# A change to a kernel

A Trainium2 kernel in raw Bass. Each change is traced through the code before it is run; then its result is given, and at the end why.

## The inputs

From the reference program:

~~~python
D_MODEL = 1024
BATCH = 1
SEQ = 128
DEPTH = 2
DEC_BATCH = 1
DEC_SEQ = 256
PAST_LEN = 128
GRID_W = 64
N_EVEN = (DEPTH + 1) // 2
N_ODD = DEPTH // 2
NORM_EPS = 1e-6
ROPE_BASE = 10000.0
HA = 4
DKA = 128
DVA = 128
GLA_CHUNK = 16
HB = 4
DKB = 128
DVB = 128
MLSTM_CHUNK = 64
HQ_C = 8
HKV_C = 2
G_C = HQ_C // HKV_C
HD_C = 64
WINDOW = 128
BAND_BLOCK = 128
H_D = 8
D_CQ = 384
D_C = 256
NOPE = 64
ROPE = 32
VD = 64
Q_BLOCK = 128
D_FF = -(-8 * D_MODEL // (3 * 256)) * 256
MIX_EVEN = HA * DVA + HB * DVB
MIX_ODD = HQ_C * HD_C + H_D * VD
EVEN_SPLITS = (HA * DKA, HA * DKA, HA * DKA, HA * DVA, HA * DVA, HB * DKB, HB * DKB, HB * DVB, HB * DVB, 4 * HB)
ODD_SPLITS = (HQ_C * HD_C, HKV_C * HD_C, HKV_C * HD_C, D_CQ, D_C, ROPE)
P_EVEN = sum(EVEN_SPLITS)
P_ODD = sum(ODD_SPLITS)
F32 = jnp.float32
kernel_name = 'hybrid_diffusion_prefix_trunk_step'
~~~

The reference program's inputs, by name, type and shape:

~~~text
x_prompt: float32 [1, 128, 1024]
x_sample: float32 [1, 256, 1024]
state_hgrn: float32 [1, 1, 2, 4, 128, 128]
state_mlstm_c: float32 [1, 1, 2, 4, 128, 128]
state_mlstm_n: float32 [1, 1, 2, 4, 128]
state_mlstm_m: float32 [1, 1, 2, 4]
cache_swa_k: float32 [1, 1, 128, 2, 64]
cache_swa_v: float32 [1, 1, 128, 2, 64]
cache_mla_ckv: float32 [1, 1, 128, 256]
cache_mla_krope: float32 [1, 1, 128, 32]
c: float32 [1, 1024]
c_ctx: float32 [1024]
w_in_even: float32 [1, 1024, 4624]
hgrn_lower_bounds: float32 [2, 2, 512]
hgrn_norm_g: float32 [1, 128]
mlstm_gate_bias: float32 [1, 4, 4]
mlstm_norm_g: float32 [1, 128]
w_out_even: float32 [1, 1024, 1024]
w_in_odd: float32 [1, 1024, 1440]
swa_sink: float32 [1, 8]
mla_q_norm_g: float32 [1, 384]
mla_w_uq: float32 [1, 384, 768]
mla_kv_norm_g: float32 [1, 256]
mla_w_uk: float32 [1, 256, 512]
mla_w_uv: float32 [1, 256, 512]
w_out_odd: float32 [1, 1024, 1024]
ada_w: float32 [2, 1024, 6144]
ada_b: float32 [2, 6144]
norm1_g: float32 [2, 1024]
norm2_g: float32 [2, 1024]
ffn_w1: float32 [2, 1024, 2816]
ffn_w3: float32 [2, 1024, 2816]
ffn_w2: float32 [2, 2816, 1024]
final_norm_g: float32 [1024]
~~~

## The kernel

This version passes the check below. Parts that the changes do not touch are left out, as marked.

~~~python
from contextlib import ExitStack
import numpy as np
import concourse.bass as bass
from concourse import mybir
F32 = mybir.dt.float32
F32R = mybir.dt.float32r
I32 = mybir.dt.int32
ALU = mybir.AluOpType
ACT = mybir.ActivationFunctionType
AX = mybir.AxisListType
P = 128
D = 1024
DT = D // P
TC = 128
TL = 256
T = TC + TL
NCH = T // P
H = 4
FF = 2816
FT = FF // P
WE = 4624
WO = 1440
EPS = 1e-6
HS = 8
TK = T + P
BIG = 1e30
TURN_LAG, VALUE_LAG = 2, 3
PR = TURN_LAG + 1
LEVELS = [0, 1, 2, 4, 8, 16, 32, 64]
ROWS = {}
# ... lines 31 to 36 left out
NROWS = _n
CONSTS = {}
# ... lines 39 to 45 left out
NCONST = _n
def shape_constants():
    out = np.zeros((P, NCONST), np.float32)
    def put(name, value):
        a, k = CONSTS[name]
        out[:value.shape[0], a:a + k] = value.reshape(value.shape[0], k)
# ... lines 52 to 55 left out
    for name, d, n in (("swa", 64, 2), ("mla", 32, 4)):
# ... lines 57 to 69 left out
        put(name + "_cos", np.tile(cos, (n, 1)))
        put(name + "_sin", np.tile(sin, (n, 1)))
# ... lines 72 to 76 left out
    put("tri_b", (s >= t).astype(np.float32))
    put("big_f", np.where(s > t, BIG, 0).astype(np.float32))
    put("big_b", np.where(s < t, BIG, 0).astype(np.float32))
    put("band0", np.where(t > s, -BIG, 0).astype(np.float32))
    put("band1", np.where(t < s, -BIG, 0).astype(np.float32))
    rep = np.zeros((P, P), np.float32)
    rep[96:] = np.tile(np.eye(32, dtype=np.float32), (1, 4))
    put("rep", rep)
    return out
ADA_PLACES = {"start": 4, "norm0": 1, "hgrn_norm": 3, "mlstm": 6, "mlstm_norm": 1, "norm1": 1, "norm2": 1,
              "projections": 1, "attention": 5, "norm3": 1}
assert sum(ADA_PLACES.values()) == 24
def ada_pairs(place):
    at = 0
    for name, n in ADA_PLACES.items():
        if name == place:
            return range(at, at + n)
        at += n
    raise KeyError(place)
def plan_units():
    units = []
    add = lambda name, n, kt, cols, first=0: units.extend((name, first + i, kt, cols) for i in range(n))
    def ada(place):
        units.extend((f"ada{p // 12}", 2 * (p % 12) + i, DT, 256) for p in ada_pairs(place) for i in range(2))
    ada("start")
    add("in0", 1, DT, 256)
    ada("norm0")
    add("in0", 6, DT, 256, 1)
    add("gates", 1, DT, 16)
    add("in0", 11, DT, 256, 7)
    add("out0", 2, DT, 256)
    for place in ("hgrn_norm", "mlstm", "mlstm_norm"):
        ada(place)
    add("out0", 2, DT, 256, 2)
    add("up0", 2, DT, 256)
    ada("norm1")
    add("up0", FT - 2, DT, 256, 2)
    add("down0", 16, 11, 128)
    add("in1", 2, DT, 256)
    ada("norm2")
    add("in1", 3, DT, 256, 2)
    add("in1", 1, DT, 160, 5)
    add("uq", 2, 3, 384)
    ada("projections")
    add("uk", 2, 2, 256)
    add("uv", 2, 2, 256)
    add("out1", 2, DT, 256)
# ... lines 124 to 130 left out
def build(nc, I, O):
    units = plan_units()
    RAW, SPLIT = 3, 2
    number = {(n, i): u for u, (n, i, _, _) in enumerate(units)}
# ... lines 135 to 139 left out
    with ctx:
        def sb(name, shape, dt=F32):
            return ctx.enter_context(nc.sbuf_tensor(name, shape, dt))
        def sem(name):
            return ctx.enter_context(nc.semaphore(name))
        X = sb("X", [P, DT, T])
        h_hi = sb("h_hi", [P, DT, T], F32R)
        h_lo = sb("h_lo", [P, DT, T], F32R)
        raw = [sb(f"raw{i}", [P, 2048]) for i in range(RAW)]
# ... lines 149 to 152 left out
        ada_b_col = sb("ada_b_col", [P, 96])
        cond = sb("cond", [P, DT, 2])
        ada_row = sb("ada_row", [2, 2, 512])
        mod = sb("mod", [P, 2, 48, 2])
# ... lines 157 to 170 left out
        def overlay(tensors):
            with ExitStack() as phase:
                return [phase.enter_context(nc.sbuf_tensor(n, s, dt)) for n, s, dt in tensors]
        xtok, vec_rows, ada_rows = overlay([
            ("xtok", [P, NCH, D], F32), ("vec_rows", [P, P], F32), ("ada_rows", [96, P], F32)])
        HB = [P, H, T]
# ... lines 177 to 180 left out
        (qc, kT, vt, cqf, ckvf, cq_hi, cq_lo, ckv_hi, ckv_lo, kr4, qn, qr, kn, vm, krr, rt, pr, pT,
         cin_k, cin_c, cin_r, out_k, out_c, out_r, st) = overlay([
            ("qc", [P, 4, T], F32), ("kT", [P, TK], F32), ("vt", [P, 4, P], F32), ("cqf", [P, 3, T], F32),
            ("ckvf", [P, 2, T], F32), ("cq_hi", [P, 3, T], F32R), ("cq_lo", [P, 3, T], F32R),
            ("ckv_hi", [P, 2, TK], F32R), ("ckv_lo", [P, 2, TK], F32R), ("kr4", [P, TK], F32),
            ("qn", [P, 4, T], F32), ("qr", [P, 2, T], F32), ("kn", [P, 4, TK], F32), ("vm", [P, 4, 512], F32),
            ("krr", [P, T], F32), ("rt", [P, 2, TL], F32), ("pr", [P, PR, 512], F32), ("pT", [P, 2, 512], F32),
            ("cin_k", [P, P], F32), ("cin_c", [P, 256], F32), ("cin_r", [P, 4, 32], F32),
            ("out_k", [P, P], F32), ("out_c", [P, 256], F32), ("out_r", [P, 32], F32), ("st", [P, PR, 5, 4], F32)])
        u_hi, u_lo, sa, uf = overlay([
            ("u_hi", [P, FT, T], F32R), ("u_lo", [P, FT, T], F32R), ("sa", [P, 2, T], F32), ("uf", [P, 2, T], F32)])
        def cst(name):
            a, k = CONSTS[name]
            return const[:, a:a + k]
        ident, ones = cst("ident"), cst("ones")
        flat = lambda t: t[:].rearrange("p a b -> p (a b)")
        kt4 = [flat(kf)[:, 0:512], flat(kf)[:, 512:1024], flat(kf)[:, 1024:1536], flat(q)[:, 1024:1536]]
        ob = kb
        S1 = flat(q)[:, 0:1024].rearrange("p (d h v) -> p d h v", d=2, h=H)
        Sout = flat(PX)[:, 0:1024].rearrange("p (d h v) -> p d h v", d=2, h=H)
# ... lines 201 to 207 left out
        G = gates[:, 0:48].rearrange("p (c j) -> p c j", c=NCH)
        LF = gates[:, 64:88].rearrange("p (c d h) -> p c d h", c=NCH, d=2)
        LE = gates[:, 96:120].rearrange("p (c d h) -> p c d h", c=NCH, d=2)
        GB = gates[:, 128:176].rearrange("p (c k h) -> p c k h", c=NCH, k=4)
        m_out = gates[0:4, 176:178]
        n_out = flat(SI)[0:1, 512:1536].rearrange("p (d h k) -> p d h k", d=2, h=H)
        QK = flat(kf)[:, 0:1280].rearrange("p (b n) -> p b n", b=2)
# ... lines 215 to 222 left out
        bank = [ctx.enter_context(nc.psum_tensor(f"bank{i}", [P, 512], F32)) for i in range(8)]
        class Ring:
            def __init__(self, name, banks):
                self.name, self.banks, self.n, self.at = name, banks, len(banks), {}
                self.done = sem(name + "_filled")
                self.free = [sem(f"{name}{b}_read") for b in banks]
            def fill(self, pe, key):
                m = self.at[key] = len(self.at)
                if m >= self.n:
                    pe.wait_ge(self.free[m % self.n], m // self.n)
                return bank[self.banks[m % self.n]]
            def filled(self, eng, key):
                eng.wait_ge(self.done, self.at[key] + 1)
                return bank[self.banks[self.at[key] % self.n]]
            def read(self, key):
                return self.free[self.at[key] % self.n]
            def was_read(self, eng, key):
                eng.wait_ge(self.read(key), self.at[key] // self.n + 1)
        dense = Ring("dense", [0, 1, 2])
        adas = Ring("ada", [3])
        misc = Ring("misc", [5, 6, 7])
        pvs = Ring("pv", [4])
        STAT = bank[4]
        S = {}
        def signal(*names):
            for n in names:
                S[n] = sem(n)
        signal("raw_in0", "raw_in1", "raw_in2", "hi_ready", "lo_ready", "half_used")
        signal("const_in", "c_in", "rest_in", "rows_in", "adab_in", "small_in", "m0_in", "x_in", "state_in", "c0_in", "cache_in")
        signal("lb_exp")
        signal("sq_ready", "stat_done", "stat_read", "rstd_ready", "ht_ready", "hhi_ready", "h_ready")
        signal("uhi_ready", "u_ready")
        signal("pe_own", "dve_own", "act_own")
        signal("raw_f", "level_ready", "kfin_ready", "qi_ready",
               "s_out")
        signal("gates_log", "gates_ready", "gates_abs", "rows_m", "rows_done", "A_ready", "k_in_ready", "h_done", "m_sent", "c_sent")
        signal("mo_sq", "mo_rstd", "mo_t")
        signal("roped", "cq_sq", "cq_rstd", "cq_t", "cqhi", "cq_ready", "ckv_ready", "cache_ready", "odd_sent",
               "neg_max", "p_ready", "pv_hi")
        signal("y_ready", "y_sent")
        release = {}
        raw_need, seen = [], [0] * RAW
        pieces = {u: (2 if n.startswith("up") else 6 if n == "uq" else 4 if n == "in1" and i < 2 else 1)
                  for u, (n, i, _, _) in enumerate(units)}
        for u in range(len(units)):
            seen[u % RAW] += 16 * pieces[u]
            raw_need.append(seen[u % RAW])
        raw_in = [S["raw_in0"], S["raw_in1"], S["raw_in2"]]
        block = ctx.enter_context(nc.Block())
        def mix_part(h, tile):
            kind, part, j = tile
            base = 0 if kind == "swa" else 4
            return h[:, base + 2 * j:base + 2 * j + 2, 0:P] if part == "ctx" else h[:, base + j, P:T]
        def mix_bank(bk, tile):
            return bk[:, 0:2 * P].rearrange("p (j t) -> p j t", j=2) if tile[1] == "ctx" else bk[:, 0:2 * P]
        marks = {}
        def mark(mm, key):
            marks[key] = len(marks) + 1
            mm.then_inc(S["half_used"], 1)
# ... lines 282 to 287 left out
                for h in (2 * j, 2 * j + 1):
                    for t in (1, 2):
                        jobs.append((kind, [h], t, P, T))
                        job_tile.append((kind, "lat", j))
        ends = [(n == 0 or job_tile[n - 1] != job_tile[n], n == len(jobs) - 1 or job_tile[n + 1] != job_tile[n])
                for n in range(len(jobs))]
        def pv_at(n, h):
            kind, heads, t, _, _ = jobs[n]
            return (h - heads[0]) // 2 * P if t == 0 else (t - 1) * P
        at_jobs = [4 * (i + 1) for i in range(len(ada_pairs("attention")))]
        fill_after = {n: [p] for n, p in zip(at_jobs, ada_pairs("attention"))}
        starts = []
        for n, (kind, heads, t, _, _) in enumerate(jobs):
            starts.append({(i, 0) for i in range(2)} if t == 0 else ({(0, 0)} if t == 1 else set()))
        @block.tensor
        def _(pe):
            def raw_unit(u):
                pe.wait_ge(raw_in[u % RAW], raw_need[u])
                return raw[u % RAW][:, 0:2048].rearrange("p (k n) -> p k n", k=DT)
            def weight(u, kt, k, c, n=P):
                at = units[u][3] * k + c
                return w_hi[split_index[u] % SPLIT][:, at:at + n], w_lo[split_index[u] % SPLIT][:, at:at + n]
            def three(out, terms, first=True, last=True):
                for j, (s_hi, s_lo, m_hi, m_lo) in enumerate(terms):
                    pe.matmul(out, s_hi, m_hi, start=first and j == 0, stop=False)
                    pe.matmul(out, s_hi, m_lo, start=False, stop=False)
                    mm = pe.matmul(out, s_lo, m_hi, start=False, stop=last and j == len(terms) - 1)
                return mm
            def unit_ready(u):
                pe.wait_ge(S["lo_ready"], split_index[u] + 1)
            def features(key, u, c, k_tiles=DT, x=(h_hi, h_lo), n=T):
                out = dense.fill(pe, key)[:, 0:n]
                unit_ready(u)
                three(out, [(*weight(u, k_tiles, k, c), x[0][:, k, 0:n], x[1][:, k, 0:n]) for k in range(k_tiles)])\
                    .then_inc(dense.done, 1)
                release[u] = (dense.done, dense.at[key] + 1)
            def first_features(keys, u, ready):
                outs = [dense.fill(pe, key)[:, 0:T] for key in keys]
                unit_ready(u)
                for k in range(DT):
                    pe.wait_ge(S["h_ready"], ready + k + 1)
                    for i, out in enumerate(outs):
                        mm = three(out, [(*weight(u, DT, k, i * P), h_hi[:, k, :], h_lo[:, k, :])], k == 0, k == DT - 1)
                        if k == DT - 1:
                            mm.then_inc(dense.done, 1)
                release[u] = (dense.done, dense.at[keys[1]] + 1)
            def tokens(key, u, c, n, chunk, k_tiles=DT, x=(h_hi, h_lo), out=None, more=False, last=True):
                bk = dense.fill(pe, key) if out is None else out[0]
                at = 0 if out is None else out[1]
# ... lines 337 to 347 left out
                    mm.then_inc(dense.done, 1)
                    release[u] = (dense.done, dense.at[key] + 1)
                return bk
            def turn(ring, key, parts):
                bk = ring.fill(pe, key)
                for at, src in parts:
                    rows, cols = src.shape
                    tr = pe.transpose(bk[0:cols, at:at + rows], src, const[0:rows, 0:rows])
                tr.then_inc(ring.done, 1)
            def modulation(place, pairs=None, between=None):
                for p in (ada_pairs(place) if pairs is None else pairs):
                    out = adas.fill(pe, ("ada", p))
                    for i in range(2):
                        u = number[(f"ada{p // 12}", 2 * (p % 12) + i)]
                        w = raw_unit(u)
                        for k in range(DT):
                            mm = pe.matmul(out[0:2, 256 * i:256 * i + 256], cond[:, k, :], w[:, k, :],
                                           start=i == 0 and k == 0, stop=k == DT - 1, skip_group_check=True)
                        if i == 0:
                            mark(mm, ("ada", p))
                            release[u] = (S["half_used"], marks[("ada", p)])
                            if between is not None:
                                between()
                                between = None
                    mm.then_inc(adas.done, 1)
                    release[u] = (adas.done, adas.at[("ada", p)] + 1)
                    if p % 2:
                        out = adas.fill(pe, ("mod", p // 2))
                        for j in range(8):
                            tr = pe.transpose(out[:, 2 * j:2 * j + 2],
                                              ada_row[:, j // 4, j % 4 * P:j % 4 * P + P], const[0:2, 0:2])
                        tr.then_inc(adas.done, 1)
            def stat(n):
                for i in range(2):
                    pe.wait_ge(S["sq_ready"], 2 * n + i + 1)
                    mm = pe.matmul(bank[4][:, 0:T], ones, sq[:, i, :], start=i == 0, stop=i == 1)
                mm.then_inc(S["stat_done"], 1)
            def out_projection(l, ready):
                first_features([("out", l, m) for m in range(2)], number[(f"out{l}", 0)], ready)
                for m in range(2, DT):
                    features(("out", l, m), number[(f"out{l}", m // 2)], m % 2 * P)
            def ffn(l, ready):
                first_features([("gate", l, 0), ("up", l, 0)], number[(f"up{l}", 0)], ready)
                for f in range(1, FT):
                    u = number[(f"up{l}", f)]
                    features(("gate", l, f), u, 0)
                    features(("up", l, f), u, P)
                for m in range(DT):
                    out = dense.fill(pe, ("down", l, m))[:, 0:T]
                    for half in range(2):
                        u = number[(f"down{l}", 2 * m + half)]
                        unit_ready(u)
                        for k in range(11):
                            f = 11 * half + k
                            if m == 0:
                                pe.wait_ge(S["u_ready"], FT * l + f + 1)
                            mm = three(out, [(*weight(u, 11, k, 0), u_hi[:, f, :], u_lo[:, f, :])],
                                       f == 0, f == FT - 1)
                        if half == 0:
                            mark(mm, ("half", l, m))
                            release[u] = (S["half_used"], marks[("half", l, m)])
                    mm.then_inc(dense.done, 1)
                    release[u] = (dense.done, dense.at[("down", l, m)] + 1)
            pe.wait_ge(S["const_in"], 16)
            pe.wait_ge(S["c_in"], 32)
            turn(misc, "cond", [(0, vec_rows[0:2 * DT, :])])
            misc.was_read(pe, "cond")
            modulation("start", range(0, 1))
            pe.wait_ge(S["x_in"], 32)
            for c in range(NCH):
                for g in range(2):
                    turn(dense, ("x", c, g), [(j * P, xtok[:, c, (4 * g + j) * P:(4 * g + j + 1) * P])
                                              for j in range(4)])
# ... lines 421 to 425 left out
            out = misc.fill(pe, "rowb")
            pe.matmul(out[:, 0:32], ones[0:1, :], row_in[:, :], start=True, stop=True).then_inc(misc.done, 1)
            modulation("start", range(1, 3))
            stat(0)
# ... lines 430 to 435 left out
            def level(i):
                pe.wait_ge(S["level_ready"], i + 1)
                for c in range(NCH):
                    out = misc.fill(pe, ("level", i, c))
                    for h in range(H):
                        mm = pe.matmul(out[:, h * P:(h + 1) * P], Kd[:, h, c * P:(c + 1) * P],
                                       Qd[:, h, c * P:(c + 1) * P], start=h == 0, stop=h == H - 1,
                                       skip_group_check=True)
                    mm.then_inc(misc.done, 1)
# ... lines 445 to 520 left out
            def mix_norm(kind, n0, place, squares):
                pairs = ada_pairs(place)
                for h in range(H):
                    modulation(place, pairs[h:h + 1])
                    pe.wait_ge(S["mo_sq"], n0 + h + 1)
                    out = misc.fill(pe, (kind, h))
                    pe.matmul(out[:, 0:T], ones, squares[:, h, :], start=True, stop=True).then_inc(misc.done, 1)
            mix_norm("hg_norm", 0, "hgrn_norm", hg_sq)
            def qk(h):
                bk = dense.fill(pe, ("qk", h))
                blocks = [(0, 0), (1, 1), (1, 2), (2, 2)]
                for i, (s, t) in enumerate(blocks):
                    mm = pe.matmul(bk[:, i * P:(i + 1) * P], km[:, h, s * P:(s + 1) * P], qm[:, h, t * P:(t + 1) * P],
                                   start=i == 0, stop=i == 3, skip_group_check=True)
                mm.then_inc(dense.done, 1)
                bk = dense.fill(pe, ("qk10", h))
                pe.matmul(bk[:, 0:P], km[:, h, 2 * P:3 * P], qm[:, h, P:2 * P], start=True, stop=True)\
                    .then_inc(dense.done, 1)
            def decays(j):
# ... lines 540 to 543 left out
                M = row_M[:, d, :]
# ... lines 545 to 553 left out
            def sums(j):
# ... lines 555 to 585 left out
                pe.matmul(bk[0:1, P:2 * P], Ew[:, j % 2, at:at + 1], k_tok[:, h * P:(h + 1) * P],
                          start=False, stop=True, skip_group_check=True).then_inc(misc.done, 1)
            qk(0)
            pe.wait_ge(S["rows_done"], 2)
# ... lines 590 to 612 left out
            def rotate(key, matrix, src):
                out = misc.fill(pe, key)
                pe.matmul(out[:, 0:TL], matrix, src, start=True, stop=True).then_inc(misc.done, 1)
# ... lines 616 to 626 left out
            def norm_of(key, k_tiles, n0):
                out = misc.fill(pe, key)
                for k in range(k_tiles):
                    pe.wait_ge(S["cq_sq"], n0 + k + 1)
                    mm = pe.matmul(out[:, 0:T], ones, sq[:, k % 2, :], start=k == 0, stop=k == k_tiles - 1)
                    if k < k_tiles - 1:
                        mark(mm, (key, k))
                mm.then_inc(misc.done, 1)
# ... lines 635 to 699 left out
            def turned(n, job):
                kind, heads, t, k0, nk = job
                pe.wait_ge(S["p_ready"], n + 1)
                w = len(heads) * nk
                turn(misc, ("pT", n), [(i * P, pr[:, n % PR, i * P:(i + 1) * P]) for i in range(w // P)])
            def values(n, job):
                kind, heads, t, k0, nk = job
                misc.was_read(pe, ("pT", n))
                first, last = ends[n]
                if first:
                    pv_bank[0] = pvs.fill(pe, ("pv", job_tile[n]))
                for i, h in enumerate(heads):
                    b = h % 2 * 64
                    at = pv_at(n, h)
                    for k in range(nk // P):
                        chunk = k0 // P + k
                        v = (vt[:, chunk, h // 4 * 64:h // 4 * 64 + 64] if kind == "swa"
                             else vm[:, chunk, h * 64:h * 64 + 64])
                        mm = pe.matmul(pv_bank[0][b:b + 64, at:at + P], v,
                                       pT[:, n % 2, (i * nk + k * P):(i * nk + (k + 1) * P)],
                                       start=k == 0 and (i, at) in starts[n], stop=k == nk // P - 1,
                                       skip_group_check=True)
                if last:
                    mm.then_inc(pvs.done, 1)
                else:
                    mark(mm, ("pv", n))
# ... lines 726 to 793 left out
        def _(pool):
            for s, u in enumerate(split_units):
                n = units[u][2] * units[u][3]
                pool.wait_ge(S["hi_ready"], s + 1)
                pool.tensor_tensor(w_lo[s % SPLIT][:, 0:n], raw[u % RAW][:, 0:n],
                                   w_hi[s % SPLIT][:, 0:n].bitcast(F32), ALU.subtract).then_inc(S["lo_ready"], 1)
        @block.scalar
        def _(act):
            own = [0]
            split_at = [0]
            def step(ins):
                own[0] += 1
                ins.then_inc(S["act_own"], 1)
                act.wait_ge(S["act_own"], own[0])
            def split_to(end):
                while split_at[0] < min(end, len(split_units)):
                    s = split_at[0]
                    u = split_units[s]
                    n = units[u][2] * units[u][3]
                    act.wait_ge(raw_in[u % RAW], raw_need[u])
                    if s >= SPLIT:
                        act.wait_ge(*release[split_units[s - SPLIT]])
                    act.activation(w_hi[s % SPLIT][:, 0:n], raw[u % RAW][:, 0:n], ACT.Copy)\
                        .then_inc(S["hi_ready"], 1)
                    split_at[0] += 1
            def ahead(name, i, last=None):
                s = split_index[number[(name, i)]]
                split_to(min(s + SPLIT, last if last is not None else s + SPLIT))
            def end_of(name, n):
                return split_index[number[(name, n - 1)]] + 1
            def evacuate(ring, key, dst, src, func=ACT.Copy, **kw):
                bk = ring.filled(act, key)
                act.activation(dst, src(bk), func, **kw).then_inc(ring.read(key), 1)
            def square(src, i):
                act.activation(sq[:, i % 2, :], src, ACT.Square).then_inc(S["cq_sq"], 1)
            def norm(n, base, high=True):
                act.activation(table_col[:, :], eps_col[:, :], ACT.Ln)
                act.wait_ge(S["stat_done"], n + 1)
                act.activation(rstd[:, 0, :], bank[4][:, 0:T], ACT.Ln, bias=eps_col[:, :], scale=1.0 / D)\
                    .then_inc(S["stat_read"], 1)
                act.wait_ge(S["stat_read"], n + 1)
                act.activation(rstd[:, 0, :], rstd[:, 0, :], ACT.Exp, scale=-0.5).then_inc(S["rstd_ready"], 1)
                if n == 0:
                    split_to(SPLIT)
                if high:
                    l, k = n // 2, 3 * (n % 2)
                    for m in range(DT):
                        act.wait_ge(S["ht_ready"], base + m + 1)
                        for c, a, b in ((1, 0, TC), (0, TC, T)):
                            ins = act.activation(h_hi[:, m, a:b], ht[:, m % 2, a:b], ACT.Identity,
                                                 bias=mod[:, l, 8 * k + m, c:c + 1])
                        ins.then_inc(S["hhi_ready"], 1)
            def out_projection(l, n):
                for m in range(DT):
                    ahead(f"out{l}", m // 2, end_of(f"up{l}", FT))
                split_to(split_index[number[(f"up{l}", 0)]] + SPLIT)
            def ffn(l, n):
                end = end_of(f"up{l}", FT)
                for f in range(FT):
                    ahead(f"up{l}", f)
                    bk = dense.filled(act, ("gate", l, f))
                    if f >= 2:
                        dense.was_read(act, ("up", l, f - 2))
                    act.activation(sa[:, f % 2, :], bk[:, 0:T], ACT.Silu).then_inc(dense.read(("gate", l, f)), 1)
                    dense.was_read(act, ("up", l, f))
                    act.activation(u_hi[:, f, :], uf[:, f % 2, :], ACT.Copy).then_inc(S["uhi_ready"], 1)
                for m in range(DT):
                    split_to(split_index[number[(f"down{l}", 2 * m + 1)]] + SPLIT)
                split_to(end_of(f"down{l}", 16) + SPLIT)
            def load_rows(name):
                at, k = ROWS[name]
                a = I[name]
                src = {1: lambda: a.rearrange("(r e) -> r e", e=P),
                       2: lambda: a.rearrange("n (r e) -> (n r) e", e=P),
                       3: lambda: a.rearrange("n d (r e) -> (n d r) e", e=P),
                       5: lambda: a.rearrange("b n d h e -> (b n d h) e")}[len(a.shape)]()
                act.dma_start(vec_rows[at:at + k, :], src)\
                    .then_inc(S["c_in" if name in ("c", "c_ctx") else "rows_in"], 16)
# ... lines 872 to 874 left out
            act.activation(cond[:, :, :], bk[:, 0:2 * DT].rearrange("p (c k) -> p k c", c=2), ACT.Silu)\
                .then_inc(misc.read("cond"), 1)
            for name in list(ROWS)[2:]:
                load_rows(name)
# ... lines 879 to 887 left out
            act.wait_ge(S["raw_f"], 1)
            act.activation(lbt[:, 0:2, :], lbt[:, 0:2, :], ACT.Exp).then_inc(S["lb_exp"], 1)
            split_to(1)
            norm(0, 0)
# ... lines 892 to 939 left out
            def head_rms(kind, src, squares):
                for h in range(H):
                    act.activation(squares[:, h, :], src[:, h, :], ACT.Square).then_inc(S["mo_sq"], 1)
                for h in range(H):
                    bk = misc.filled(act, (kind, h))
                    act.activation(squares[:, h, :], bk[:, 0:T], ACT.Ln, bias=eps_col[:, :], scale=1.0 / P)\
                        .then_inc(misc.read((kind, h)), 1)
                for h in range(H):
                    misc.was_read(act, (kind, h))
                    act.activation(squares[:, h, :], squares[:, h, :], ACT.Exp, scale=-0.5)\
                        .then_inc(S["mo_rstd"], 1)
            def head_high(h, base):
                act.wait_ge(S["ht_ready"], base + h + 1)
                act.activation(h_hi[:, base - 8 + h, :], ht[:, h % 2, :], ACT.Copy).then_inc(S["hhi_ready"], 1)
# ... lines 954 to 963 left out
            def take_qk(h):
                if h >= 2:
                    act.wait_ge(S["A_ready"], 2 * (h - 1))
                evacuate(dense, ("qk", h), QK[:, h % 2, 0:512], lambda b: b[:, :])
                evacuate(dense, ("qk10", h), QK[:, h % 2, 512:640], lambda b: b[:, 0:P])
            def decays(j):
                h, d = j // 2, j % 2
                bk = dense.filled(act, ("M", j))
                if j >= 2:
                    act.wait_ge(S["k_in_ready"], j - 1)
                    misc.filled(act, ("C", j - 2))
                cuts = (0, P, T, 512) if d == 0 else (0, P, 2 * P, 512)
                for c in range(NCH):
                    e = act.activation(Ew[:, j % 2, cuts[c]:cuts[c + 1]], bk[:, cuts[c]:cuts[c + 1]], ACT.Exp,
                                       scale=-1.0, bias=GB[:, c, d, h:h + 1])
                e.then_inc(dense.read(("M", j)), 1)
# ... lines 980 to 1004 left out
            norm(1, 16)
            act.wait_ge(S["s_out"], 16)
            act.wait_ge(S["m_sent"], 16)
            act.wait_ge(S["c_sent"], 32)
            ffn(0, 2)
            cache = [(cin_k[:], I["cache_swa_k"].rearrange("b n t h e -> (b n t) (h e)")),
                     (vt[:, 3, :], I["cache_swa_v"].rearrange("b n t h e -> (b n t) (h e)")),
                     (cin_c[:], I["cache_mla_ckv"].rearrange("b n t e -> (b n t) e"))]
            cache += [(cin_r[:, i, :], I["cache_mla_krope"].rearrange("b n t e -> (b n t) e")) for i in range(4)]
            for dst, src in cache:
                act.dma_start(dst, src).then_inc(S["cache_in"], 16)
            norm(2, 24)
            end = end_of("uv", 2)
            for j in range(4):
                ahead("in1", j // 2, end)
                evacuate(dense, ("qc", j), qc[:, j, :], lambda b: b[:, 0:T])
            ahead("in1", 2, end)
            evacuate(dense, ("kc",), kT[:, 0:T], lambda b: b[:, 0:T])
            evacuate(dense, ("vc",), vt[:, 0:3, :], lambda b: b[:, 0:T].rearrange("p (c e) -> p c e", c=3))
# ... lines 1024 to 1124 left out
        def _(dve):
            own = [0]
            col = lambda name, i=None: (vec[:, ROWS[name][0]:ROWS[name][0] + ROWS[name][1]] if i is None
                                        else vec[:, ROWS[name][0] + i:ROWS[name][0] + i + 1])
            def step(ins):
                own[0] += 1
                ins.then_inc(S["dve_own"], 1)
                dve.wait_ge(S["dve_own"], own[0])
            def modulation(place, pairs=None):
                for p in (ada_pairs(place) if pairs is None else pairs):
                    bk = adas.filled(dve, ("ada", p))
                    dve.tensor_copy(ada_row[:, p % 2, :], bk[0:2, :]).then_inc(adas.read(("ada", p)), 1)
                    if p % 2:
                        l, g = p // 12, p % 12 // 2
                        bk = adas.filled(dve, ("mod", p // 2))
                        dve.tensor_tensor(mod[:, l, 8 * g:8 * g + 8, :], bk[:, 0:16].rearrange("p (j c) -> p j c", c=2),
                                          ada_b_col[:, 48 * l + 8 * g:48 * l + 8 * g + 8].unsqueeze(2)
                                          .to_broadcast([P, 8, 2]), ALU.add).then_inc(adas.read(("mod", p // 2)), 1)
                        adas.was_read(dve, ("mod", p // 2))
            def gains(n):
                l, k = n // 2, 1 + 3 * (n % 2)
                step(dve.tensor_scalar(gain[:, n], mod[:, l, 8 * k:8 * k + 8, :], 1.0, None, ALU.add))
                g = vec[:, ROWS[f"norm{n % 2 + 1}_g"][0] + 8 * l:][:, 0:8]
                step(dve.tensor_tensor(gain[:, n], gain[:, n], g.unsqueeze(2).to_broadcast([P, 8, 2]), ALU.mult))
            def norm(n, base, place):
                l, k = n // 2, 3 * (n % 2)
                def low(m):
                    dve.wait_ge(S["hhi_ready"], base + m + 1)
                    for c, a, b in ((1, 0, TC), (0, TC, T)):
                        ins = dve.scalar_tensor_tensor(h_lo[:, m, a:b], ht[:, m % 2, a:b], mod[:, l, 8 * k + m, c:c + 1],
                                                       h_hi[:, m, a:b].bitcast(F32), ALU.add, ALU.subtract)
                    ins.then_inc(S["h_ready"], 1)
                gains(n)
                dve.wait_ge(S["rstd_ready"], n + 1)
                for m in range(DT):
                    if m >= 2:
                        dve.wait_ge(S["h_ready"], base + m - 1)
                    for c, a, b in ((1, 0, TC), (0, TC, T)):
                        ins = dve.scalar_tensor_tensor(ht[:, m % 2, a:b], X[:, m, a:b], gain[:, n, m, c:c + 1],
                                                       rstd[:, 0, a:b], ALU.mult, ALU.mult)
                    ins.then_inc(S["ht_ready"], 1)
                    if m:
                        low(m - 1)
                    modulation(place, ada_pairs(place)[m:m + 1])
                low(DT - 1)
            def add_squares(n, m):
                if m == 0:
                    step(dve.tensor_tensor(sq[:, 0, :], X[:, 0, :], X[:, 0, :], ALU.mult))
                elif m < DT - 1:
                    step(dve.tensor_tensor(sq[:, 1, :], X[:, m, :], X[:, m, :], ALU.mult))
                    ins = dve.tensor_tensor(sq[:, 0, :], sq[:, 0, :], sq[:, 1, :], ALU.add)
                    if m < DT - 2:
                        step(ins)
                    else:
                        ins.then_inc(S["sq_ready"], 1)
                        dve.wait_ge(S["sq_ready"], 2 * n + 1)
                else:
                    dve.tensor_tensor(sq[:, 1, :], X[:, m, :], X[:, m, :], ALU.mult).then_inc(S["sq_ready"], 1)
            def residual(key, n, l, m, k):
                bk = dense.filled(dve, key)
                for c, a, b in ((1, 0, TC), (0, TC, T)):
                    ins = dve.scalar_tensor_tensor(X[:, m, a:b], bk[:, a:b], mod[:, l, 8 * k + m, c:c + 1],
                                                   X[:, m, a:b], ALU.mult, ALU.add)
                ins.then_inc(dense.read(key), 1)
                dense.was_read(dve, key)
                add_squares(n, m)
            def ffn(l):
                def low_u(f):
                    dve.wait_ge(S["uhi_ready"], FT * l + f + 1)
                    dve.tensor_tensor(u_lo[:, f, :], uf[:, f % 2, :], u_hi[:, f, :].bitcast(F32), ALU.subtract)\
                        .then_inc(S["u_ready"], 1)
                for f in range(FT):
                    dense.was_read(dve, ("gate", l, f))
                    bk = dense.filled(dve, ("up", l, f))
                    if f >= 2:
                        dve.wait_ge(S["u_ready"], FT * l + f - 1)
                    dve.tensor_tensor(uf[:, f % 2, :], sa[:, f % 2, :], bk[:, 0:T], ALU.mult)\
                        .then_inc(dense.read(("up", l, f)), 1)
                    if f:
                        low_u(f - 1)
                low_u(FT - 1)
                for m in range(DT):
                    residual(("down", l, m), 2 * l + 2, l, m, 5)
            dve.memset(eps_col[:, :], EPS).then_inc(S["dve_own"], 1)
            own[0] += 1
            modulation("start", range(0, 1))
            for c in range(NCH):
                for g in range(2):
                    bk = dense.filled(dve, ("x", c, g))
                    dve.tensor_copy(X[:, 4 * g:4 * g + 4, c * P:(c + 1) * P],
                                    bk[:, :].rearrange("p (j t) -> p j t", j=4)).then_inc(dense.read(("x", c, g)), 1)
            bk = misc.filled(dve, "vec")
            dve.tensor_copy(vec[:, :], bk[:, 0:NROWS]).then_inc(misc.read("vec"), 1)
            bk = misc.filled(dve, "ada_b")
            dve.tensor_copy(ada_b_col[:, :], bk[:, 0:96]).then_inc(misc.read("ada_b"), 1)
            bk = misc.filled(dve, "rowb")
            dve.tensor_copy(rowb[:, :], bk[:, 0:32]).then_inc(misc.read("rowb"), 1)
# ... lines 1222 to 1230 left out
            dve.tensor_tensor(lbt[:, 1, :], b1, lbt[:, 2, :], ALU.subtract).then_inc(S["raw_f"], 1)
            dve.wait_ge(S["lb_exp"], 1)
            step(dve.tensor_tensor(lbt[:, 2, :], lbt[:, 0, :], lbt[:, 1, :], ALU.add))
            step(dve.reciprocal(lbt[:, 2, :], lbt[:, 2, :]))
# ... lines 1235 to 1247 left out
            def gate_step(i):
                G5 = G.rearrange("p c (d k h) -> p c d k h", d=2, k=2)
                if i == 1:
# ... lines 1251 to 1254 left out
                    dense.was_read(dve, "gates")
                    dve.engine_nop().then_inc(S["gates_ready"], 1)
                    step(dve.tensor_scalar(LF, G5[:, :, :, 1, :], 0.0, None, ALU.min))
                elif i == 2:
# ... lines 1259 to 1286 left out
            for i, L in enumerate(LEVELS):
# ... lines 1288 to 1292 left out
                else:
# ... lines 1294 to 1296 left out
                    A, B = 0, 1
# ... lines 1298 to 1336 left out
            for d, tot in ((0, lambda h: PF[:, h, 2 * P - 1:2 * P]), (1, lambda h: SI[:, h, 2 * P:2 * P + 1])):
                bk = misc.filled(dve, ("kv", 2 + d))
                for h in range(H):
                    ins = dve.scalar_tensor_tensor(S1[:, d, h, :], S0[:, d, h, :], tot(h), bk[:, h * P:(h + 1) * P],
                                                   ALU.mult, ALU.add)
                ins.then_inc(misc.read(("kv", 2 + d)), 1)
            for c in range(NCH):
                bk = dense.filled(dve, ("hg_o", c))
# ... lines 1345 to 1347 left out
            def head_out(h, src, gate, g, squares, n0, base):
                dve.wait_ge(S["mo_rstd"], n0 + h + 1)
                dve.tensor_tensor(src[:, h, :], src[:, h, :], squares[:, h, :], ALU.mult).then_inc(S["mo_t"], 1)
                dve.wait_ge(S["mo_t"], n0 + h + 1)
                if h >= 2:
                    dve.wait_ge(S["h_ready"], base + h - 1)
                dve.scalar_tensor_tensor(ht[:, h % 2, :], src[:, h, :], g, gate[:, h, :], ALU.mult, ALU.mult)\
                    .then_inc(S["ht_ready"], 1)
            def head_low(h, base):
                dve.wait_ge(S["hhi_ready"], base + h + 1)
                dve.tensor_tensor(h_lo[:, base - 8 + h, :], ht[:, h % 2, :],
                                  h_hi[:, base - 8 + h, :].bitcast(F32), ALU.subtract).then_inc(S["h_ready"], 1)
            dve.wait_ge(S["s_out"], 16)
            def weights(j):
# ... lines 1362 to 1369 left out
                else:
                    dve.tensor_tensor(A[:, 0:2 * P], E[:, 0:2 * P], qk[:, 0:2 * P], ALU.mult)
                    ins = dve.tensor_tensor(A[:, 2 * P:], E[:, 2 * P:], qk[:, 3 * P:5 * P], ALU.mult)
                ins.then_inc(S["A_ready"], 1)
                bk = misc.filled(dve, ("ss", j))
                dve.tensor_tensor(qs[j % 2], qm[:, h, P:T], bk[:, 0:TL], ALU.mult).then_inc(misc.read(("ss", j)), 1)
# ... lines 1376 to 1383 left out
            for j in range(2 * H):
# ... lines 1385 to 1395 left out
                if d == 0:
                    dve.engine_nop().then_inc(S["h_done"], 1)
                else:
                    dve.tensor_tensor(hm[:, h, :], hm[:, h, :], hf, ALU.add).then_inc(S["h_done"], 1)
# ... lines 1400 to 1508 left out
_INS = ["x_prompt", "x_sample", "state_hgrn", "state_mlstm_c", "state_mlstm_n", "state_mlstm_m",
# ... lines 1510 to 1513 left out
_OUTS = [(1, TC, D), (1, TL, D), (1, 1, 2, H, P, P), (1, 1, 2, H, P, P), (1, 1, 2, H, P), (1, 1, 2, H),
         (1, 1, TC, 2, 64), (1, 1, TC, 2, 64), (1, 1, TC, 256), (1, 1, TC, 32)]
def kernel(**inputs):
# ... lines 1517 to 1519 left out
    arrays, I, O = {}, {}, []
    for name in _INS + ["shape_constants"]:
        a = np.ascontiguousarray(inputs[name] if name in inputs else shape_constants())
        arrays[f"in_{name}"] = a
        I[name] = nc.dram_tensor(f"in_{name}", a.shape, mybir.dt.from_np(a.dtype), kind="ExternalInput").ap()
    for i, shape in enumerate(_OUTS):
        O.append(nc.dram_tensor(f"out_{i}", shape, F32, kind="ExternalOutput").ap())
# ... lines 1527 to 1530 left out
~~~

## The check

Each version is built for the chip and then run in the instruction-level simulator with its race detector on. The run must end, and the outputs must be finite and agree with the reference within bounds. A version can fail by a data race, a semaphore race, a deadlock, NaN or inf, wrong values, a read of memory that it has not written, or a refusal by the build. The simulator fills memory that was never written with NaN and refuses most reads of bytes that still belong to an earlier tile. The race detector takes semaphore waits and drains, with what follows from them, as order. Queue order serves between TensorE's matmuls and transposes, except in the row-tile case below; on another engine it does not order a compute instruction's write after an earlier compute instruction's read, whatever the distance. It also counts as data races, when nothing orders them, two engines on one PSUM bank and 32-partition quadrant, reads included; two matmuls from different row tiles of one tiling mode into one bank and quadrant; and two Pool instructions in which different Q7 cores both read or both write the same 16 partitions, the cores being counted from each operand's start partition. A wait on an engine's compute instruction covers its earlier compute instructions. Most reads of SBUF or PSUM bytes last written under another tensor's name are refused, padding included.

## Change 1, to the kernel above

~~~diff
--- before.py
+++ after.py
@@ -83,9 +83,11 @@
     rep[96:] = np.tile(np.eye(32, dtype=np.float32), (1, 4))
     put("rep", rep)
     return out
-ADA_PLACES = {"start": 4, "norm0": 1, "hgrn_norm": 3, "mlstm": 6, "mlstm_norm": 1, "norm1": 1, "norm2": 1,
-              "projections": 1, "attention": 5, "norm3": 1}
+ADA_PLACES = {"start": 4, "norm0": 1, "hgrn_norm": 1, "mlstm": 4, "mlstm_norm": 1, "norm1": 1, "ffn0": 8,
+              "norm2": 1, "projections": 0, "attention": 2, "norm3": 1}
 assert sum(ADA_PLACES.values()) == 24
+VADA = 2 * ADA_PLACES["ffn0"]
+VADA_UP = VADA // 2
 def ada_pairs(place):
     at = 0
     for name, n in ADA_PLACES.items():
@@ -110,8 +112,15 @@
     add("out0", 2, DT, 256, 2)
     add("up0", 2, DT, 256)
     ada("norm1")
-    add("up0", FT - 2, DT, 256, 2)
-    add("down0", 16, 11, 128)
+    vada = [(f"ada{p // 12}", 2 * (p % 12) + i, DT, 256) for p in ada_pairs("ffn0") for i in range(2)]
+    for f in range(2, FT):
+        add("up0", 1, DT, 256, f)
+        if f % 2 and f // 2 < VADA_UP + 1 and f >= 3:
+            units.append(vada[f // 2 - 1])
+    for i in range(16):
+        add("down0", 1, 11, 128, i)
+        if i % 2 == 0:
+            units.append(vada[VADA_UP + i // 2])
     add("in1", 2, DT, 256)
     ada("norm2")
     add("in1", 3, DT, 256, 2)
@@ -187,8 +196,9 @@
             ("krr", [P, T], F32), ("rt", [P, 2, TL], F32), ("pr", [P, PR, 512], F32), ("pT", [P, 2, 512], F32),
             ("cin_k", [P, P], F32), ("cin_c", [P, 256], F32), ("cin_r", [P, 4, 32], F32),
             ("out_k", [P, P], F32), ("out_c", [P, 256], F32), ("out_r", [P, 32], F32), ("st", [P, PR, 5, 4], F32)])
-        u_hi, u_lo, sa, uf = overlay([
-            ("u_hi", [P, FT, T], F32R), ("u_lo", [P, FT, T], F32R), ("sa", [P, 2, T], F32), ("uf", [P, 2, T], F32)])
+        u_hi, u_lo, sa, uf, vada_sum = overlay([
+            ("u_hi", [P, FT, T], F32R), ("u_lo", [P, FT, T], F32R), ("sa", [P, 2, T], F32), ("uf", [P, 2, T], F32),
+            ("vada_sum", [P, 4, 2, 256], F32)])
         def cst(name):
             a, k = CONSTS[name]
             return const[:, a:a + k]
@@ -249,7 +259,7 @@
                 S[n] = sem(n)
         signal("raw_in0", "raw_in1", "raw_in2", "hi_ready", "lo_ready", "half_used")
         signal("const_in", "c_in", "rest_in", "rows_in", "adab_in", "small_in", "m0_in", "x_in", "state_in", "c0_in", "cache_in")
-        signal("lb_exp")
+        signal("lb_exp", "vada_part", "vada_ready")
         signal("sq_ready", "stat_done", "stat_read", "rstd_ready", "ht_ready", "hhi_ready", "h_ready")
         signal("uhi_ready", "u_ready")
         signal("pe_own", "dve_own", "act_own")
@@ -268,6 +278,12 @@
             seen[u % RAW] += 16 * pieces[u]
             raw_need.append(seen[u % RAW])
         raw_in = [S["raw_in0"], S["raw_in1"], S["raw_in2"]]
+        first_vada = ada_pairs("ffn0")[0]
+        def vada_unit(n):
+            p = first_vada + n // 2
+            return number[(f"ada{p // 12}", 2 * (p % 12) + n % 2)]
+        for n in range(VADA):
+            release[vada_unit(n)] = (S["vada_ready"], n + 1)
         block = ctx.enter_context(nc.Block())
         def mix_part(h, tile):
             kind, part, j = tile
@@ -294,6 +310,8 @@
         def pv_at(n, h):
             kind, heads, t, _, _ = jobs[n]
             return (h - heads[0]) // 2 * P if t == 0 else (t - 1) * P
+        vada_at_up = {4 * q + 7: q for q in range(VADA_UP // 2)}
+        vada_at_down = {min(2 * q + 2, DT - 1): VADA_UP // 2 + q for q in range(VADA_UP // 2)}
         at_jobs = [4 * (i + 1) for i in range(len(ada_pairs("attention")))]
         fill_after = {n: [p] for n, p in zip(at_jobs, ada_pairs("attention"))}
         starts = []
@@ -354,6 +372,15 @@
                     rows, cols = src.shape
                     tr = pe.transpose(bk[0:cols, at:at + rows], src, const[0:rows, 0:rows])
                 tr.then_inc(ring.done, 1)
+            def vada_columns(q):
+                out = adas.fill(pe, ("vada", q))
+                pe.wait_ge(S["vada_ready"], 2 * q + 2)
+                for j in range(4):
+                    for c in range(2):
+                        part = vada_sum[:, (2 * q + j // 2) % 4, c, j % 2 * P:j % 2 * P + P]
+                        mm = pe.matmul(out[:, 2 * j + c:2 * j + c + 1], part, ones[:, 0:1],
+                                       start=j == 0 and c == 0, stop=True, skip_group_check=True)
+                mm.then_inc(adas.done, 1)
             def modulation(place, pairs=None, between=None):
                 for p in (ada_pairs(place) if pairs is None else pairs):
                     out = adas.fill(pe, ("ada", p))
@@ -392,6 +419,8 @@
                     u = number[(f"up{l}", f)]
                     features(("gate", l, f), u, 0)
                     features(("up", l, f), u, P)
+                    if l == 0 and f in vada_at_up:
+                        vada_columns(vada_at_up[f])
                 for m in range(DT):
                     out = dense.fill(pe, ("down", l, m))[:, 0:T]
                     for half in range(2):
@@ -408,6 +437,8 @@
                             release[u] = (S["half_used"], marks[("half", l, m)])
                     mm.then_inc(dense.done, 1)
                     release[u] = (dense.done, dense.at[("down", l, m)] + 1)
+                    if l == 0 and m in vada_at_down:
+                        vada_columns(vada_at_down[m])
             pe.wait_ge(S["const_in"], 16)
             pe.wait_ge(S["c_in"], 32)
             turn(misc, "cond", [(0, vec_rows[0:2 * DT, :])])
@@ -1011,6 +1042,7 @@
                      (vt[:, 3, :], I["cache_swa_v"].rearrange("b n t h e -> (b n t) (h e)")),
                      (cin_c[:], I["cache_mla_ckv"].rearrange("b n t e -> (b n t) e"))]
             cache += [(cin_r[:, i, :], I["cache_mla_krope"].rearrange("b n t e -> (b n t) e")) for i in range(4)]
+            adas.filled(act, ("vada", VADA // 2 - 1))
             for dst, src in cache:
                 act.dma_start(dst, src).then_inc(S["cache_in"], 16)
             norm(2, 24)
@@ -1188,6 +1220,34 @@
                 ins.then_inc(dense.read(key), 1)
                 dense.was_read(dve, key)
                 add_squares(n, m)
+            def vada_product(n):
+                u = vada_unit(n)
+                w = raw[u % RAW][:, 0:2048].rearrange("p (k n) -> p k n", k=DT)
+                dve.wait_ge(raw_in[u % RAW], raw_need[u])
+                if n >= 4:
+                    adas.filled(dve, ("vada", (n - 4) // 2))
+                for k in range(DT):
+                    for c in range(2):
+                        total = vada_sum[:, n % 4, c, :]
+                        done = 2 * DT * n + 2 * k + c
+                        if k == 0:
+                            dve.tensor_scalar(total, w[:, k, :], cond[:, k, c:c + 1], None, ALU.mult)\
+                                .then_inc(S["vada_part"], 1)
+                        else:
+                            dve.wait_ge(S["vada_part"], done - 1)
+                            ins = dve.scalar_tensor_tensor(total, w[:, k, :], cond[:, k, c:c + 1], total,
+                                                           ALU.mult, ALU.add)
+                            ins.then_inc(S["vada_part"], 1)
+                dve.wait_ge(S["vada_part"], 2 * DT * (n + 1))
+                dve.engine_nop().then_inc(S["vada_ready"], 1)
+            def vada_bias(q):
+                p = first_vada + q
+                l, t = p // 12, 4 * (p % 12)
+                bk = adas.filled(dve, ("vada", q))
+                dve.tensor_tensor(mod[:, l, t:t + 4, :], bk[:, 0:8].rearrange("p (j c) -> p j c", c=2),
+                                  ada_b_col[:, 48 * l + t:48 * l + t + 4].unsqueeze(2).to_broadcast([P, 4, 2]),
+                                  ALU.add).then_inc(adas.read(("vada", q)), 1)
+                adas.was_read(dve, ("vada", q))
             def ffn(l):
                 def low_u(f):
                     dve.wait_ge(S["uhi_ready"], FT * l + f + 1)
@@ -1202,9 +1262,18 @@
                         .then_inc(dense.read(("up", l, f)), 1)
                     if f:
                         low_u(f - 1)
+                    if l == 0:
+                        if f % 2 and 3 <= f < 2 * VADA_UP + 3:
+                            vada_product(f // 2 - 1)
+                        if f in vada_at_up:
+                            vada_bias(vada_at_up[f])
                 low_u(FT - 1)
                 for m in range(DT):
+                    if l == 0:
+                        vada_product(VADA_UP + m)
                     residual(("down", l, m), 2 * l + 2, l, m, 5)
+                    if l == 0 and m in vada_at_down:
+                        vada_bias(vada_at_down[m])
             dve.memset(eps_col[:, :], EPS).then_inc(S["dve_own"], 1)
             own[0] += 1
             modulation("start", range(0, 1))
~~~

### Trace

1. The hunks in order.
- ADA_PLACES: new counts, a new place "ffn0", VADA = 16, VADA_UP = 8.
- plan_units: ada units are interleaved with up0 and down0, which shifts the raw slots.
- Overlay: vada_sum [P,4,2,256] is appended after uf.
- Signals: vada_part and vada_ready are added. release is preset for the 16 vada units.
- Tables: vada_at_up and vada_at_down.
- PE: vada_columns uses bank 3 through the adas ring, called in ffn(0).
- ACT: adas.filled(("vada", 7)) before the cache DMAs.
- DVE: vada_product and vada_bias, called in ffn(0).

2. Do the pairs add up and arrive in time? 4+1+1+4+1+1+8+1+0+2+1 = 24. start takes 0-3, norm0 4, hgrn_norm 5, mlstm 6-9, mlstm_norm 10, norm1 11, ffn0 12-19, norm2 20, attention 21-22, norm3 23. Group g needs pairs 2g and 2g+1. Residual out0 uses group 2 (pairs 4, 5). norm(1) uses groups 3 and 4 (6-9). down0 uses group 5 (10, 11). norm(2) uses groups 0 and 1 of layer 1 (12-15), out1 group 2 (16, 17), norm(3) groups 3 and 4 (18-21), and down1 group 5 (22, 23). Each group completes before its use. Pair 20 leaves ada_row[:,0] for pair 21's transposes, and nothing between writes that row.

3. Could a hidden caller break on the new counts? mix_norm and the DVE norm slice with `pairs[h:h+1]`, so short lists are harmless there. The callers for mlstm and projections are left out. `between` runs only if at least one pair exists, so a `between` passed with "projections" would now be lost. Those lines are not printed, so this stays a residual risk and not a finding.

4. Unit plan: f = 3,5,...,17 passes `f // 2 < 9` and appends vada[0..7]. Even i = 0,...,14 appends vada[8..15]. DVE calls vada_product(f//2-1) for odd f from 3 to 17, giving 0..7, then 8+m for m = 0..7. Plan order and consumption order match.

5. Does the three-slot raw ring deadlock? The order is up2, up3, v0, up4, up5, v1, up6, up7, v2. v1 reuses v0's slot, and so on. The loader therefore stops at v1 until vada_ready is 1, which DVE gives at the end of f = 3. ACT at f = 5 needs up6 behind v1. ACT has by then finished f = 4, whose `dense.was_read(act, ("up", l, f))` puts DVE past product(0). Middle trip: ACT at f = 9 needs up10 behind v3, which needs v2's release at DVE f = 7. That is earlier. After v7 come up18, up19 and up20, where up20 reuses v7's slot. ACT needs up20 at f = 19, after DVE f = 18. No cycle closes.

6. The down part is d0, v8, d1, d2, v9, d3, d4, v10, ..., v15, d15, in1_0, in1_1. v9 needs vada_ready 9, from DVE at m = 0 before residual 0, which needs only v8 and ("vada",2). PE for down 0 needs d0 and d1, neither behind v9. in1_1 reuses v15's slot and needs product(15) at m = 7, which waits for ("vada",5), issued by PE after down 4. ACT's last split also waits for d15's dense.done. Everything advances. The loader's own lines are left out; it already had to honour release for ada units.

7. Columns against products. PE calls q = 0,1,2,3 after up 7,11,15,19, then 4,5,6,7 after down 2,4,6,7, since min(8,7) = 7. q = 0 waits for vada_ready 2, given at f = 5. q = 3 waits for 8, given at f = 17. q = 4 waits for 10, given at m = 1. q = 7 waits for 16, given at m = 7 before the residual. DVE product(4) at f = 11 waits for q = 0, issued after up 7. Product(10) at m = 2 waits for q = 3, and product(12) at m = 4 waits for q = 4, both earlier on PE. Bank 3's fill for q waits for bias(q-1), which DVE makes at the same f or m as the earlier columns. No hang.

8. Is the accumulation in vada_sum ordered? Instruction number is 16n+2k+c. The wait `done - 1` means all through index done-2 have completed, exactly (k-1, c). The k = 0 write follows the previous product's full wait for 16(n+1). Slot n%4 was read by PE for pair (n-4)//2, and adas.filled covers that. n = 5 waits for q = 0, which read slots 0 and 1. The nop comes after the full count, so vada_ready really means the raw reads ended, and the slot's next DMA is safe.

9. Is the result right? out[m] = sum over p of part[p,m]·1, with part the sum over k of w[p,k,n]·cond[p,k,c]. That is the former product. Unit j//2 and half j%2 give feature block 4(p%12)+j, and c is the inner column, matching the rearrange in vada_bias. The first matmul's start clears bank 3's bits on all quadrants. The other seven columns then overwrite, as the Trainium skill's PSUM page says of clear bits. All eight have M = 128 and full K, so no row tiles differ. Shapes are stationary [128,128] and moving [128,1], both F32 in SBUF, output one column of one bank.

10. Operands on DVE: raw, cond and total all start at partition 0, so there is no quadrant mismatch. cond was written by ACT, and DVE is behind it through PE's earlier ada matmuls. raw is read after the full raw_need. bias reads one PSUM tensor and one SBUF tensor. Only one engine at a time touches bank 3.

11. Overlay hazards. vada_sum sits at offset 33792·2+3072·2 = 73728 to 81920. In the odd overlay, cin_k starts at 76800, so the ACT cache DMAs now land on vada_sum. The new line `adas.filled(act, ("vada", VADA // 2 - 1))` waits for the last PE read, which follows every DVE write. vt still lies over u_hi, covered by ACT's wait on d15's release. Earlier even-phase users: DVE's first vada_sum write at f = 3 follows dense.filled("up",3), and ACT's gate reads follow its waits on s_out, m_sent and c_sent. DVE's own earlier reads are covered by its u_ready wait. pT and st come much later.

12. Space: the u overlay is 81920 bytes. The odd overlay sums to about 80752, so growth over the maximum is at most 1168 bytes, and none if the unprinted even overlay is larger. The whole total cannot be formed.

13. mod visibility: vada_bias increments the read semaphore and waits on it. ACT reads mod in norm(2) only after ht_ready. Group 0 and 1 of layer 1 were written at f = 7 to 19.

14. No fault is found in the printed lines. The riskiest new access is the cache DMA over vada_sum, closed by ACT's added adas.filled, with the raw ring's in-order loading next. What remains is hidden callers of the resized places and space. The forecast is a pass.

Verdict before the run: it passes the check (chance of passing: 82 in 100).

### Result

The version passed the check.

## Why change 1 passed

A near version failed with a data race:

~~~text
RaceCondition: Single-core race (core 0)
WRITE(cin_c) without proper synchronization with prior op READ(vada_sum) which is PE instruction #3444, but this WRITE is only synchronized with PE instructions through #3443. The current op is SDMA packets on HWDGE queue of Activation (qActDynamicHW) engines 0,1,2,3,4,5,6,7,8,9,10,11,12,13,14,15 (#25 on engine 0).
Prior Instruction I-3983 :  PE Matmult wait:S[vada_ready]>=16 out=[dt.float32@bank3_set:[[512, 128], [1, 1]]] in=[dt.float32@const_set+128:[[3456, 128], [1, 1]], dt.float32@vada_sum_set+1024:[[2048, 128], [1, 128]]] start_tensor_calc=True stop_tensor_calc=True tile_size=(128, 128) tile_position=(0, 0) 
[cut]
~~~

From that version to this one:

~~~diff
--- before.py
+++ after.py
@@ -1043,4 +1043,5 @@
                      (cin_c[:], I["cache_mla_ckv"].rearrange("b n t e -> (b n t) e"))]
             cache += [(cin_r[:, i, :], I["cache_mla_krope"].rearrange("b n t e -> (b n t) e")) for i in range(4)]
+            adas.filled(act, ("vada", VADA // 2 - 1))
             for dst, src in cache:
                 act.dma_start(dst, src).then_inc(S["cache_in"], 16)
~~~

The riskiest place is the reuse of bytes between two overlays. `vada_sum` covers bytes 73728 to 81920 of the overlay. In the odd overlay `cin_k` starts at 76800, `cin_c` covers 77312 to 78336 and `cin_r` ends at 78848, so ACT's cache DMAs into these three tensors write over `vada_sum`.

`adas.filled(act, ("vada", VADA // 2 - 1))` makes ACT wait for pair 7's last matmul. Those matmuls wait for `vada_ready` 16, so every DVE write has finished too.

The near version lacks exactly this line. Its message names WRITE(cin_c) against READ(vada_sum) by PE #3444, with `wait:S[vada_ready]>=16` and `vada_sum_set+1024`. Element 1024 is slot 2, first half, c = 0, the first matmul of q = 7, at bytes 77824 to 78336, inside `cin_c`.

ACT was ordered only through #3443. Its last split waits for the release of the last down unit, and `vada_columns` for m = 7 is issued after that unit. `cin_k` meets only slot 1, last read by q = 6, which is issued before down 7 and so covered.

The rule comes from the message and the check: a DMA write over bytes that PE reads needs a semaphore order after that read.

The trace in hindsight. The forecast was right. Step 11 decided it: it placed `vada_sum` at 73728 to 81920 and `cin_k` at 76800, and closed the DMA overlap with the added `adas.filled`, the line whose absence failed the near version. Step 3 rested on left-out callers of the resized places, step 5 on the left-out loader and step 12 on an unprinted overlay and total. The pass settles those doubts for the build and the simulator; behaviour on a chip was not run.

To carry over. When a tensor is appended to one overlay, compute its byte range in the other overlays too. For each DMA that later lands there, find the issuing engine's wait on the last reader, since a wait on an instruction issued just before that reader does not cover it.
